# A change to a kernel

A Trainium2 kernel in Tile for eight cores. Each change is traced through the code before it is run; then its result is given, and at the end why.

## The inputs

From the reference program:

~~~python
D_MODEL = 1024
BATCH = 1
SEQ = 512
DEPTH = 2
GRID_W = 64
CTX_LEN = 256
HEAD_DIM = 64
N_GROUPS = 4
GROUP_W = D_MODEL // N_GROUPS
A_HEADS = GROUP_W // HEAD_DIM
A_KV_HEADS = A_HEADS // 2
A_WINDOW = 128
BLK = 128
CONV_CH = GROUP_W
CONV_K = 31
C_HEADS = GROUP_W // HEAD_DIM
C_QK_DIM = HEAD_DIM // 2
C_V_DIM = HEAD_DIM
D_HEADS = GROUP_W // HEAD_DIM
NA_KH = 8
NA_KW = 16
FFN_HIDDEN = -(-8 * D_MODEL // (3 * 256)) * 256
PROJ_SIZES = (A_HEADS * HEAD_DIM, A_KV_HEADS * HEAD_DIM, A_KV_HEADS * HEAD_DIM,
              2 * CONV_CH,
              C_HEADS * 2 * C_QK_DIM, C_HEADS * 2 * C_QK_DIM, C_HEADS * C_V_DIM,
              D_HEADS * HEAD_DIM, D_HEADS * HEAD_DIM, D_HEADS * HEAD_DIM)
IN_WIDTH = sum(PROJ_SIZES)
SPLIT_IDX = tuple(int(v) for v in np.cumsum(PROJ_SIZES)[:-1])
MIX_WIDTH = A_HEADS * HEAD_DIM + CONV_CH + C_HEADS * C_V_DIM + D_HEADS * HEAD_DIM
ROPE_BASE = 10000.0
EPS = 1e-6
NEG_INF = -1e30
_drawn_inputs = setup_float32
def setup_float32(seed: int = 0) -> dict:
    key = jax.random.key(0)
    ks = jax.random.split(key, 25)
    nrm = lambda k, shape, s: jax.random.normal(k, shape, jnp.float32) * s
    D, F = D_MODEL, FFN_HIDDEN
    return {
        'x': nrm(ks[0], (BATCH, SEQ, D), 1.0),
        'c': nrm(ks[1], (BATCH, D), 1.0),
        'ctx': nrm(ks[2], (BATCH, CTX_LEN, D), 1.0),
        'c_ctx': nrm(ks[3], (D,), 1.0),
        'norm1_g': 1.0 + nrm(ks[4], (DEPTH, D), 0.1),
        'norm2_g': 1.0 + nrm(ks[5], (DEPTH, D), 0.1),
        'w_ada': nrm(ks[6], (DEPTH, D, 6 * D), 0.5 * D ** -0.5),
        'b_ada': nrm(ks[7], (DEPTH, 6 * D), 0.02),
        'w_in': nrm(ks[8], (DEPTH, D, IN_WIDTH), D ** -0.5),
        'w_out': nrm(ks[9], (DEPTH, MIX_WIDTH, D), MIX_WIDTH ** -0.5),
        'attn_sink': nrm(ks[10], (DEPTH, A_HEADS), 1.0),
        'conv_w': nrm(ks[11], (DEPTH, CONV_K, 1, CONV_CH), CONV_K ** -0.5),
        'conv_b': nrm(ks[12], (DEPTH, CONV_CH), 0.02),
        'conv_ln_g': 1.0 + nrm(ks[13], (DEPTH, CONV_CH), 0.1),
        'conv_ln_b': nrm(ks[14], (DEPTH, CONV_CH), 0.02),
        'diff_lq1': nrm(ks[15], (DEPTH, C_QK_DIM), 0.1),
        'diff_lk1': nrm(ks[16], (DEPTH, C_QK_DIM), 0.1),
        'diff_lq2': nrm(ks[17], (DEPTH, C_QK_DIM), 0.1),
        'diff_lk2': nrm(ks[18], (DEPTH, C_QK_DIM), 0.1),
        'diff_subln_g': 1.0 + nrm(ks[19], (DEPTH, C_V_DIM), 0.1),
        'na_rpb': nrm(ks[20], (DEPTH, D_HEADS, 2 * NA_KH - 1, 2 * NA_KW - 1), 0.1),
        'w_gate': nrm(ks[21], (DEPTH, D, F), D ** -0.5),
        'w_up': nrm(ks[22], (DEPTH, D, F), D ** -0.5),
        'w_down': nrm(ks[23], (DEPTH, F, D), F ** -0.5),
        'final_g': 1.0 + nrm(ks[24], (D,), 0.1),
    }
def setup_float32(seed=0):
    import zlib
    import numpy as np
    out = dict(_drawn_inputs(seed))
    spreads = {}
    factors = {'norm1_g': 2.672,
     'attn_sink': 64.0,
     'conv_b': 8.0,
     'conv_ln_g': 3.744,
     'conv_ln_b': 8.0,
     'diff_lq1': 8.0,
     'diff_lk1': 8.0,
     'diff_lq2': 8.0,
     'diff_lk2': 7.139,
     'diff_subln_g': 3.607,
     'na_rpb': 8.0}
    for name, (base, spread) in spreads.items():
        noise = np.random.default_rng([zlib.crc32(name.encode()), seed]).standard_normal(out[name].shape)
        drawn = base * np.exp(spread * noise) if base else spread * noise
        out[name] = __import__('jax').numpy.asarray(drawn.astype(out[name].dtype))
    for name, factor in factors.items():
        out[name] = (out[name] * factor).astype(out[name].dtype)
    return out
def setup_inputs():
    return {k: jnp.asarray(v).astype(jnp.bfloat16) for k, v in setup_float32(0).items()}
~~~

## The kernel

This version passes the check below. Parts that the changes do not touch are left out, as marked.

~~~python
import math
from contextlib import ExitStack
import ml_dtypes
import numpy as np
import concourse.bass as bass
from concourse import mybir
BF = mybir.dt.bfloat16
F32 = mybir.dt.float32
AF = mybir.ActivationFunctionType
ALU = mybir.AluOpType
AX = mybir.AxisListType
ALLC = ("core_a", "core_b", "hbm")
# ... lines 13 to 32 left out
def _consts():
# ... lines 34 to 68 left out
    addc = np.concatenate([add1.reshape(2, 128, 896), add2.reshape(2, 128, 896)], axis=2)
# ... lines 70 to 86 left out
def kernel(tc, ins, outs):
    nc = tc.nc
    V, A, T, G, SP = nc.vector, nc.scalar, nc.tensor, nc.gpsimd, nc.sync
    C = {k: nc.inline_tensor(v, name=f"tab_{k}") for k, v in _consts().items()}
    with ExitStack() as es:
        P = es.enter_context(tc.sbuf_pool(name="persist", bufs=1))
        W = es.enter_context(tc.sbuf_pool(name="work", bufs=2))
        PB = es.enter_context(tc.psum_pool(name="psb", bufs=3))
        PQ = es.enter_context(tc.psum_pool(name="pss", bufs=2))
        def big(name, dt=F32, n=1024):
            return PB.tile([128, n], dt, name=name, tag="big")
        def small(name, dt=F32, n=512):
            return PQ.tile([128, n], dt, name=name, tag="small")
        def mm(out, lhsT, rhs, start, stop):
            T.matmul(out, lhsT=lhsT, rhs=rhs, start=start, stop=stop)
# ... lines 102 to 106 left out
        def run(*gens):
            for g in gens:
                for _ in g:
                    pass
        rows = P.tile([128, 128], BF, name="rows")
# ... lines 112 to 124 left out
        A.dma_start(out=rows[0:8, :], in_=ins["c"].rearrange("o (k p) -> (o k) p", p=128))
        A.dma_start(out=rows[8:16, :], in_=ins["c_ctx"].rearrange("(k p) -> k p", p=128))
# ... lines 127 to 131 left out
            t = P.tile([128, 8, 768], BF, name=f"wada{l}", tag="wada")
# ... lines 133 to 138 left out
        wada0, _ = load_ada(0)
        load_x(SP, 1)
        off = dict(c=0, cc=8, n1=16, n2=32, fg=48, cb=56, lg=60, lb=64)
        G.dma_start(out=rows[16:32, :], in_=ins["norm1_g"].rearrange("l (k p) -> (l k) p", p=128))
        G.dma_start(out=brow[:], in_=ins["b_ada"].rearrange("l (k p) -> (l k) p", p=128))
        G.dma_start(out=rpb[:], in_=ins["na_rpb"].rearrange("l o r c -> l (o r c)").partition_broadcast(64))
        def load_rows():
            G.dma_start(out=rows[32:48, :], in_=ins["norm2_g"].rearrange("l (k p) -> (l k) p", p=128))
            G.dma_start(out=rows[48:56, :], in_=ins["final_g"].rearrange("(k p) -> k p", p=128))
            for nm, ap in (("cb", ins["conv_b"]), ("lg", ins["conv_ln_g"]), ("lb", ins["conv_ln_b"])):
                G.dma_start(out=rows[off[nm] : off[nm] + 4, :], in_=ap.rearrange("l (k p) -> (l k) p", p=128))
        for q, nm in enumerate(("diff_lq1", "diff_lk1", "diff_lq2", "diff_lk2")):
            G.dma_start(out=lqk[:, q, :], in_=ins[nm].rearrange("l f -> (l f)").partition_broadcast(128))
        def load_small():
            for l in range(2):
                G.dma_start(out=cw31[:, 32 * l : 32 * l + 32], in_=ins["conv_w"][l, :, 0, :])
            G.dma_start(out=sink[:], in_=ins["attn_sink"].rearrange("l o -> (l o)").partition_broadcast(128))
            for l in range(2):
                G.dma_start(out=subg[64:128, l : l + 1], in_=ins["diff_subln_g"][l].rearrange("(p o) -> p o", o=1))
# ... lines 158 to 183 left out
        def load_wo(l):
            src = ins["w_out"][l]
            wo[l] = P.tile([128, 10, 1024], BF, name=f"wo_{l}", tag="wo")
            return [
                SP.dma_start(out=wo[l][:, 8:10, :], in_=src[256:512].rearrange("(t p) f -> p t f", p=128)),
                SP.dma_start(out=wo[l][0:64, 4:8, :], in_=src[768:1024].rearrange("(t p) f -> p t f", p=64)),
                SP.dma_start(out=wo[l][0:64, 0:4, :], in_=src[0:256].rearrange("(t p) f -> p t f", p=64)),
                SP.dma_start(out=wo[l][64:128, 0:4, :], in_=src[512:768].rearrange("(t p) f -> p t f", p=64)),
            ]
        def load_ffn(l):
            wg[l] = P.tile([128, 8, 352], BF, name=f"wg_{l}", tag="wg")
            wu[l] = P.tile([128, 8, 352], BF, name=f"wu_{l}", tag="wu")
            wd[l] = P.tile([128, 3, 1024], BF, name=f"wd_{l}", tag="wd")
            return [
                SP.dma_start(out=wg[l][:], in_=ins["w_gate"][l].rearrange("(k p) f -> p k f", p=128)),
                SP.dma_start(out=wu[l][:], in_=ins["w_up"][l].rearrange("(k p) f -> p k f", p=128)),
                SP.dma_start(out=wd[l][:, 0:2, :], in_=ins["w_down"][l, 0:256].rearrange("(t p) f -> p t f", p=128)),
                SP.dma_start(out=wd[l][0:96, 2, :], in_=ins["w_down"][l, 256:352]),
            ]
        rope = P.tile([128, 2048], BF, name="rope")
        addc = P.tile([128, 2, 14, 64], BF, name="addc")
# ... lines 205 to 211 left out
        def load_addc():
            SP.dma_start(
                out=addc[:].rearrange("p a b c -> p (a b c)"),
                in_=C["addc"][bass.ds(b, 1)].rearrange("o p f -> (o p) f"),
# ... lines 216 to 220 left out
        ident = misc[:, 0:128]
# ... lines 222 to 236 left out
        G.memset(zeros[:], 0.0)
# ... lines 238 to 243 left out
        A.preload_act_table_set("natural_log_exp_and_others")
        warm = small("warm")
        for _ in range(20):
            mm(warm[:, 0:128], ones_d[:], ones_d[:], True, True)
        def spin(ps, n):
            for _ in range(n):
                mm(ps[:, 0:448], ones_d[:], misc[:, 0:448], True, True)
# ... lines 251 to 256 left out
        G.memset(KA[64:65, :], 1.0)
        G.memset(KC[32:33, :], 1.0)
# ... lines 259 to 264 left out
        def rsqrt(out, in_, scale=1.0):
            p0, n = in_.start_partition(), in_.shape[0]
            A.activation(out, in_, AF.Ln, bias=epsc[p0 : p0 + n, :], scale=scale)
            A.activation(out, out, AF.Exp, scale=-0.5)
        def sigmoid(out, in_):
            p0, n = in_.start_partition(), in_.shape[0]
            q0, m = out.start_partition(), out.shape[0]
            A.activation(out, in_, AF.Relu, bias=limc[p0 : p0 + n, :])
            A.activation(out, out, AF.Exp, scale=-1.0, bias=limc[q0 : q0 + m, :])
            A.activation(out, out, AF.Ln, bias=1.0)
            A.activation(out, out, AF.Exp, scale=-1.0)
# ... lines 276 to 285 left out
        vec = P.tile([128, 68], F32, name="vec")
        pv0 = small("pv0", BF, 1024)
        T.transpose(pv0[:, 0:16], rows[0:16, :], ident[0:16, 0:16])
        V.tensor_copy(vec[:, 0:16], pv0[:, 0:16])
        vcol = lambda nm, i, n=8: vec[:, off[nm] + i : off[nm] + i + n]
        scv = P.tile([128, 8, 2], BF, name="scv")
        e1 = W.tile([128, 16], F32, name="e1", bufs=1)
# ... lines 293 to 299 stand in the diff
                for k in range(8):
# ... lines 301 to 307 stand in the diff
            a, z = ((0, 16), (16, 48))[q]
            V.tensor_tensor(
                mods[l][:, a:z, :], mr[l][q][:].rearrange("p r (j s) -> p (r j) s", s=2),
                bada[:, l, a:z].unsqueeze(2).to_broadcast([128, z - a, 2]), ALU.add,
            )
            V.scalar_tensor_tensor(
                gains[l][:, q], mods[l][:, 24 * q + 8 : 24 * q + 16, :], 1.0,
                vcol(("n1", "n2")[q], 8 * l).unsqueeze(2).to_broadcast([128, 8, 2]), ALU.add, ALU.mult,
# ... lines 316 to 319 left out
        def square(c, t, act):
            o = ssq[:, 2 * c + t : 2 * c + t + 1]
            junk = W.tile([128, 1024], BF, name="junka" if act else "junkv", tag="t2k", bufs=3)
            if act:
                A.activation(junk[:], xr[c][:, t, :], AF.Square, accum_out=o)
            else:
                V.scalar_tensor_tensor(junk[:], xr[c][:, t, :], 1.0, xr[c][:, t, :], ALU.mult, ALU.mult, accum_out=o)
        def rnorm(c):
            rsqrt(rr6[:, 2 * c : 2 * c + 2], ssq[:, 2 * c : 2 * c + 2], scale=1.0 / 1024)
        def diags(c, eng):
            dg = W.tile([128, 2, 2, 128], BF, name="dg")
            for t in range(2):
                r = rr6[:, 2 * c + t : 2 * c + t + 1]
                eng.tensor_scalar(dg[:, t, 0, :], ident, r, None, op0=ALU.mult)
                if eng is V:
                    V.scalar_tensor_tensor(dg[:, t, 1, :], ident, r, dg[:, t, 0, :], ALU.mult, ALU.subtract)
                else:
                    df = W.tile([128, 128], F32, name="df", tag="t1k", bufs=8)
                    eng.tensor_scalar(df[:], ident, r, None, op0=ALU.mult)
                    eng.tensor_tensor(dg[:, t, 1, :], df[:], dg[:, t, 0, :], ALU.subtract)
            return dg
        def xpose(c, dg):
            out = []
            for n, a in ((4, 0), (2, 4), (2, 6)) if c == 1 else ((4, 0), (4, 4)):
                ps = (small if n == 2 else big)(f"px{c}{a}")
                for k in range(n):
                    for t in range(2):
                        for hl in range(2):
                            o = 256 * k + 128 * t
                            f = 128 * (a + k)
                            mm(ps[:, o : o + 128], xr[c][:, t, f : f + 128], dg[:, t, hl, :], hl == 0, hl == 1)
                out += [ps[:, 256 * k : 256 * k + 256] for k in range(n)]
            return out
        def modulate0(c, px, eng):
            s = int(c == 2)
            for k in range(4) if eng is V else range(4, 8):
                g, m = gains[0][:, 0, k, s : s + 1], mods[0][:, k, s : s + 1]
                if eng is A:
                    A.activation(H0[c][:, k, :], px[k], AF.Identity, bias=m, scale=g)
                else:
                    V.tensor_scalar(H0[c][:, k, :], px[k], g, m, op0=ALU.mult, op1=ALU.add)
# ... lines 361 to 363 left out
        e_tab = [[None, None], [None, None]]
# ... lines 365 to 367 left out
        def bias_rows():
            for l in range(2):
                src = rpb[:, l, :]
                rev = bass.AP(src.tensor, src.offset + 464, [list(src.ap[0]), [-1, 465]])
                for w, ap in ((0, rev), (1, src)):
                    A.mul(brep[:, 48 + 465 * (2 * l + w) : 513 + 465 * (2 * l + w)], ap, colc[0:64, 1:2])
                yield
# ... lines 375 to 381 stand in the diff
                    base = bscr[:]
                    SP.dma_start(
                        out=e_tab[l][w][64 * pb : 64 * pb + 64],
# ... lines 385 to 392 stand in the diff
        sg = P.tile([128, 2], F32, name="sg")
        diag = [P.tile([128, 8, 128], BF, name=f"diag{l}") for l in range(2)]
        def scalars():
            G.tensor_scalar(psink[:], sink[:], colc[:, 0:1], colc[:, 2:3], op0=ALU.mult, op1=ALU.subtract)
            G.tensor_scalar(nsink[:], psink[:], -1.0, None, op0=ALU.mult)
            pr = W.tile([128, 2, 2, 32], F32, name="lqkp", bufs=1)
            lv = lqk[:].rearrange("p q (l f) -> p q l f", l=2)
            G.tensor_tensor(pr[:, 0], lv[:, 0], lv[:, 1], ALU.mult)
            G.tensor_tensor(pr[:, 1], lv[:, 2], lv[:, 3], ALU.mult)
            yield
            sm = W.tile([128, 2, 2], F32, name="lsum", bufs=1)
            V.tensor_reduce(sm[:], pr[:], axis=AX.X, op=ALU.add)
            A.activation(sm[:], sm[:], AF.Exp)
            for l in range(2):
                li = 0.8 - 0.6 * math.exp(-0.3 * l)
                G.tensor_tensor(coef[:, l : l + 1], sm[:, 1, l : l + 1], sm[:, 0, l : l + 1], ALU.subtract)
                G.tensor_scalar(coef[:, l : l + 1], coef[:, l : l + 1], -li, colc[:, 1:2], op0=ALU.add, op1=ALU.mult)
                G.tensor_scalar(coef[:, l : l + 1], coef[:, l : l + 1], colc[:, 0:1], None, op0=ALU.add)
                G.tensor_scalar(sg[64:128, l : l + 1], subg[64:128, l : l + 1], 1.0 - li, None, op0=ALU.mult)
            yield
        def conv_diag(l):
            wr = W.tile([31, 128], BF, name="wr")
            G.tensor_tensor(
# ... lines 416 to 421 stand in the diff
            A.copy(cwt[:], pw[:, 0:8])
            G.tensor_tensor(
# ... lines 424 to 429 stand in the diff
            pxv = px[:, 0:768].rearrange("p (k t) -> p k t", k=8)
            for k in range(8):
                T.transpose(pxv[:, k, :], xin[:, 128 * k : 128 * k + 128], ident[0:96, 0:96])
            V.tensor_copy(xT[:], pxv)
        def strm(c):
            return int(c == 2)
        def norm_stats(cols):
# ... lines 437 to 439 left out
            pm = small("pnorm")
            for q in range(2):
                A.activation(sq[:, 4 * q : 4 * q + 4, 0:n], xT[:, 4 * q : 4 * q + 4, a:z], AF.Square)
                for k in range(4 * q, 4 * q + 4):
                    mm(pm[:, 0:n], ones_d[:], sq[:, k, 0:n], k == 0, k == 7)
            r = W.tile([128, 96], F32, name="rn")
            rsqrt(r[:, 0:n], pm[:, 0:n])
# ... lines 447 to 451 left out
        def norm_gather(l, n, chunks, dsts, keys):
# ... lines 453 to 455 left out
            for i, c in enumerate(chunks):
# ... lines 457 to 459 left out
                V.tensor_tensor(hs[:], xgs[i][:], mods[l][:, 24 * n : 24 * n + 8, s : s + 1].to_broadcast([128, 8, 32]), ALU.add)
                send(keys[i], dsts[i][:].rearrange("p k (r t) -> p k r t", r=8), hs[:], repeat="R p k t -> S p k R t")
        def fold(ap, nch):
            if len(ap.shape) == 2:
                return ap[:, 0 : 256 * nch].rearrange("p (c s t) -> p c s t", s=8, t=32)
            return ap.rearrange("p s (c t) -> p c s t", t=32)
        def proj(w, c, H, name):
            ps = small(name)
            for k in range(8):
                mm(ps[:, 0:256], w[:, k, :], H[:, k, :], k == 0, k == 7)
            return ps
        def proj_c(l, c, H, st):
            s = slice(256 * c, 256 * c + 256)
            ps = (big if l == 0 and c == 0 else small)(f"p2{c}")
            for k in range(8):
                mm(ps[:, 0:256], w2[l][:, k, :], H[:, k, :], k == 0, k == 7)
# ... lines 476 to 478 left out
            A.copy(raw2[:, s], ps[:, 0:256])
            yield
            if c < 2:
                mm(ps[0:64, 256:512], perm2[0:64, :], raw2[0:64, s], True, True)
# ... lines 483 to 486 left out
                G.tensor_tensor(KC[0:32, s], ta[32:64], tb[32:64], ALU.add)
                V.tensor_tensor(QC[0:32, s], ta[0:32], tb[0:32], ALU.add)
# ... lines 489 to 492 left out
            yield
# ... lines 494 to 497 left out
        def glu_out(nch, st):
            ge, raw2 = st["ge"], st["raw2"]
            G.tensor_tensor(rep0[0:32, 15:527], ge[64:96, 0:512], raw2[64:96, 0:512], ALU.mult)
            if nch == 3:
                G.tensor_tensor(rep0[0:32, 559:815], ge[64:96, 512:768], raw2[64:96, 512:768], ALU.mult)
        def proj_a(l, c, H, st):
            s = slice(256 * c, 256 * c + 256)
            ps = proj(w1[l], c, H, f"p1{c}")
            if c < 2:
                raw1 = W.tile([128, 256], BF, name="raw1")
                A.copy(raw1[:], ps[:, 0:256])
                yield
                mm(ps[:, 256:512], perm1, raw1[:], True, True)
                ta1 = W.tile([128, 256], F32, name="ta1", tag="t1k", bufs=8)
                tb1 = W.tile([128, 256], F32, name="tb1", tag="t1k", bufs=8)
                V.tensor_tensor(ta1[:], ps[:, 0:256], rope[:, 256 * c : 256 * c + 256], ALU.mult)
                V.tensor_tensor(tb1[:], ps[:, 256:512], rope[:, 512 + 256 * c : 768 + 256 * c], ALU.mult)
                G.tensor_tensor(KA[0:64, s], ta1[0:64], tb1[0:64], ALU.add)
                V.tensor_tensor(QA[0:64, s], ta1[64:128], tb1[64:128], ALU.add)
            else:
                A.copy(KA[0:64, s], ps[0:64, 0:256])
                if l == 0:
                    A.mul(QA[0:64, s], ps[64:128, 0:256], 0.125)
            yield
        def proj_v(l, c, H):
            ps = small(f"pv{c}")
            for t in range(2):
                for k in range(8):
                    mm(ps[:, 128 * t : 128 * t + 128], H[:, k, 128 * t : 128 * t + 128], wv[l][:, k, :], k == 0, k == 7)
            pvw = ps[:, 0:256].rearrange("p (t w f) -> p t w f", t=2, w=2)
            A.copy(VA[:, 2 * c : 2 * c + 2, 0:64], pvw[:, :, 0, :])
            A.mul(VC[:, 2 * c : 2 * c + 2, 64:128], pvw[:, :, 1, :], coef[:, l : l + 1])
        def conv_rep(l, q_ctx):
            n = 828 if q_ctx else 540
            px = big("px")
            for j in range(4):
                mm(px[32 * j : 32 * j + 32, 0:512], ident[0:32, 0:32], rep0[0:32, j : j + 512], True, True)
                mm(px[32 * j : 32 * j + 32, 512:n], ident[0:32, 0:32], rep0[0:32, 512 + j : n + j], True, True)
            A.copy(rep[:, 0:n], px[:, 0:n])
        def conv_out(l, q_ctx, nch):
            cs = W.tile([128, 8, 32 * nch], BF, name=f"cs{l}", tag="t15", bufs=7)
            for i, (a, n) in enumerate(((0, 512), (544, 256)) if q_ctx else ((0, 512),)):
                pc = small("pc")
                for g in range(8):
                    mm(pc[:, 0:n], diag[l][:, g, :], rep[:, a + 4 * g : a + 4 * g + n], g == 0, g == 7)
                V.tensor_copy(fold(cs[:], nch)[:, 2 * i : 2 * i + n // 256], pc[:, 0:n].rearrange("p (c s t) -> p c s t", s=8, t=32))
                yield
            send(f"cr{l}", cr[l][:], cs[:], rearrange="R p S f -> S p R f")
            yield
        def conv_norm(l, nt, st):
            pcv = small("pcv")
            for ct in range(2):
                for r in range(4):
                    mm(pcv[:, nt * ct : nt * ct + nt], ident, cr[l][:, 4 * ct + r, :], r == 0, r == 3)
            cx = W.tile([128, 2, nt], BF, name=f"cx{l}", bufs=1, tag="cx")
            for ct in range(2):
                V.tensor_scalar(cx[:, ct, :], pcv[:, nt * ct : nt * ct + nt], vcol("cb", 2 * l + ct, 1), None, op0=ALU.add)
            yield
            pmu = small("pmu")
            for ct in range(2):
                mm(pmu[:, 0:nt], ones_c[:], cx[:, ct, :], ct == 0, ct == 1)
            cd = W.tile([128, 2, nt], F32, name=f"cd{l}", bufs=1, tag="cd")
            V.tensor_tensor(cd[:], cx[:], pmu[:, 0:nt].unsqueeze(1).to_broadcast([128, 2, nt]), ALU.subtract)
            csq = W.tile([128, 2, nt], BF, name=f"csq{l}", bufs=1, tag="csq")
            A.activation(csq[:], cd[:], AF.Square)
            yield
            pvr = small("pvr")
            for ct in range(2):
                mm(pvr[:, 0:nt], ones_c[:], csq[:, ct, :], ct == 0, ct == 1)
            rr = W.tile([128, nt], F32, name=f"rr{l}", bufs=1, tag="rr")
            rsqrt(rr[:], pvr[:, 0:nt])
            V.tensor_tensor(cd[:], cd[:], rr[:].unsqueeze(1).to_broadcast([128, 2, nt]), ALU.mult)
            for ct in range(2):
                V.tensor_scalar(
                    cd[:, ct, :], cd[:, ct, :], vcol("lg", 2 * l + ct, 1), vcol("lb", 2 * l + ct, 1), op0=ALU.mult, op1=ALU.add
                )
            ce = W.tile([128, 2, nt], F32, name=f"ce{l}", bufs=1, tag="ce")
            sigmoid(ce[:], cd[:])
            yc = W.tile([128, 2, nt], BF, name=f"yc{l}", bufs=1, tag="yc")
            V.tensor_tensor(yc[:], cd[:], ce[:], ALU.mult)
            st["yc"] = yc
            yield
        KQ = ((KA, QA, 64), (KC, QC, 32))
        def att_max(l, which, q_ctx, st):
            K, Q, d = KQ[which]
            nmx = W.tile([128, 6], F32, name=f"nmx{which}")
            st[which] = nmx
            for t in range(4):
                ps = big("s")
                q = Q[:, 128 * t : 128 * t + 128]
                mm(ps[:, 0:512], q, K[:, 0:512], True, which == 1)
                if which == 0:
                    mm(ps[:, 0:512].rearrange("p (a f) -> p a f", a=8), ident, e_tab[l][1][:, 6 - 2 * t : 14 - 2 * t, :], False, True)
                mm(ps[:, 512:768], q, K[:, 512:768], True, True)
                V.tensor_reduce(nmx[:, t : t + 1], ps[:, 0:768], axis=AX.X, op=ALU.max, negate=True)
                yield
            if q_ctx:
                ps = small("sc")
                for t in range(2):
                    mm(ps[:, 256 * t : 256 * t + 256], Q[:, 512 + 128 * t : 640 + 128 * t], K[:, 512:768], True, True)
                V.tensor_reduce(nmx[:, 4:6], ps[:].rearrange("p (a f) -> p a f", a=2), axis=AX.X, op=ALU.max, negate=True)
            yield
        def att_aug(l, which, q_ctx, st):
            K, Q, d = KQ[which]
            nq, w = 6 if q_ctx else 4, 2 - which
            nmx = st[which]
            nmb = W.tile([128, 6, w], BF, name=f"nmb{which}")
            if which == 0:
                V.tensor_scalar(nmb[:, 0:nq, 0], nmx[:, 0:nq], nsink[:, l : l + 1], None, op0=ALU.min)
                A.activation(nmb[:, 0:nq, 1], nmb[:, 0:nq, 0], AF.Exp, bias=psink[:, l : l + 1])
            else:
                V.tensor_copy(nmb[:, 0:nq, 0], nmx[:, 0:nq])
            yield
# ... lines 611 to 623 stand in the diff
                    kt = 2 * kp + u
                    o = ps[:, 512 * u : 512 * u + 512]
                    bias = which == 0 and kt < 4
# ... lines 627 to 651 stand in the diff
            if which == 0:
                mm(po[:, 0:512], selrow[64:66, :], QA[64:66, 0:512], False, True)
            if q_ctx:
                for u in range(2):
                    mm(po[:, 512:768], Vt[:, 4 + u, :], PTc[:, u, :], u == 0, which == 1 and u == 1)
                if which == 0:
                    mm(po[:, 512:768], selrow[64:66, :], QA[64:66, 512:768], False, True)
            yield
            o, d = (0, 64) if which == 0 else (64, 0)
            rd = W.tile([128, 768], F32, name="rd", tag="rd", bufs=1)
            A.activation(rd[o : o + 64, 0:n], po[d : d + 64, 0:n], AF.Ln)
            A.activation(rd[o : o + 64, 0:n], rd[o : o + 64, 0:n], AF.Exp, scale=-1.0)
            out = fold(ys[o : o + 64], nch)
            num, den = fold(po[o : o + 64], nch), fold(rd[o : o + 64], nch)
            V.tensor_tensor(out, num, den, ALU.mult)
            yield
        def subln(l, nt):
            yp = yr[l][:].rearrange("p (q u) f -> p q u f", u=2)
            oc = W.tile([128, 4, nt], F32, name=f"oc{l}", tag="t15", bufs=7)
            V.tensor_tensor(oc[64:128], yp[64:128, :, 0, :], yp[64:128, :, 1, :], ALU.add)
            oq = W.tile([128, 4, nt], BF, name=f"oq{l}", bufs=1, tag="oq")
            V.tensor_tensor(oq[64:128], oc[64:128], oc[64:128], ALU.mult)
            yield
            pn = small("pn")
            mm(pn[64:128, 0 : 4 * nt], ones_h[64:128, :], oq[64:128].rearrange("p a f -> p (a f)"), True, True)
            rh = W.tile([128, 4 * nt], F32, name=f"rh{l}", tag="t15", bufs=7)
            rsqrt(rh[64:128, :], pn[64:128, 0 : 4 * nt])
            V.scalar_tensor_tensor(
                yp[64:128, :, 0, :], oc[64:128], sg[64:128, l : l + 1],
                rh[64:128, :].rearrange("p (a f) -> p a f", a=4), ALU.mult, ALU.mult,
            )
# ... lines 683 to 689 stand in the diff
            def part(m, ts):
                o = 512 * (m // 4) + nt * (m % 4)
                for t in ts:
                    kk = 64 if 4 <= t < 8 else 128
                    rhs = yc[:, t - 8, :] if t >= 8 else yr[l][0:kk, 2 * (t - 4) + 1, :] if t >= 4 else yr[l][:, 2 * t, :]
                    mm(pw[:, o : o + nt], wo[l][0:kk, t, 128 * m : 128 * m + 128], rhs, False, t == 3 and m % 4 == 3)
# ... lines 696 to 703 stand in the diff
                    V.tensor_tensor(
                        tmp[:, :, a:z], pv4[:, :, a:z],
                        mods[l][:, g0 + 4 * hf : g0 + 4 * hf + 4, s : s + 1].to_broadcast([128, 4, z - a]), ALU.mult,
                    )
                xs = xT[:, 4 * hf : 4 * hf + 4, 0:nt]
                V.tensor_tensor(xs, xs, tmp[:, :, 0:nt], ALU.add)
        def mixer_send(l, H, st):
            q_ctx = l == 0
            nch = 3 if q_ctx else 2
            nt = 32 * nch
            if l:
                G.memset(QC[32:33, :], 0.0)
                G.memset(QA[64:66, :], 0.0)
                for c in range(2):
                    gc, ga = proj_c(l, c, H[c], st), proj_a(l, c, H[c], st)
                    next(gc), next(ga), next(gc), next(ga)
                    proj_v(l, c, H[c])
                run(proj_c(l, 2, H[2], st))
            mc = att_max(l, 1, q_ctx, st)
            next(mc)
            next(mc)
# ... lines 725 to 789 stand in the diff
        def gate_up(l, H, wait=0):
            hT = W.tile([128, 3, 256], BF, name="hT", tag="t15", bufs=7)
            pg = big("pg")
            pu = small("pu")
            spin(pg, wait)
            for j, w in ((0, wg[l]), (1, wu[l])):
                for t in range(2):
                    for k in range(8):
                        o = 512 * j + 256 * t
                        mm(pg[:, o : o + 256], w[:, k, 128 * t : 128 * t + 128], H[:, k, :], k == 0, k == 7)
            for j, w in ((0, wg[l]), (1, wu[l])):
                for k in range(8):
                    mm(pu[0:96, 256 * j : 256 * j + 256], w[:, k, 256:352], H[:, k, :], k == 0, k == 7)
# ... lines 803 to 810 left out
        def down(l, c, hT):
            snd = W.tile([128, 8, 8, 32], BF, name="snd", tag="snd")
            for q in range(2):
                ps = big("dn")
                for m in range(4 * q, 4 * q + 4):
                    for t in range(3):
                        kk = 128 if t < 2 else 96
                        o = 256 * (m % 4)
                        mm(ps[:, o : o + 256], wd[l][0:kk, t, 128 * m : 128 * m + 128], hT[0:kk, t, :], t == 0, t == 2)
                f = V.tensor_copy if q == 0 else A.copy
# ... lines 821 to 826 left out
        def collect(l, c):
            pa = small("pa")
            for r in range(8):
                mm(pa[:, 0:256], ident, rcv[l][c][:, r].rearrange("p m t -> p (m t)"), r == 0, r == 7)
# ... lines 831 to 837 left out
            V.tensor_tensor(xs, xs, tmp[:], ALU.add)
        bias_pad()
        square(0, 1, False)
        square(0, 0, True)
        sigmoid(e1[:], vec[:, 0:16])
        rnorm(0)
        G.tensor_tensor(
            scv[:].rearrange("p k s -> p s k"), e1[:].rearrange("p (s k) -> p s k", s=2),
            vec[:, 0:16].rearrange("p (s k) -> p s k", s=2), ALU.mult,
        )
        sent = ada(0, 0, wada0)
        load_core()
        G.tensor_copy(colc[:], core[:, 128:132])
# ... lines 851 to 859 left out
        pv1 = small("pv1", BF, 1024)
        T.transpose(pv1[:, 0:32], rows[0:32, :], ident[0:32, 0:32])
        T.transpose(pv1[:, 128:224], brow[:], ident[0:96, 0:96])
        dg = diags(0, V)
        px0 = xpose(0, dg)
        V.tensor_copy(vec[:, 16:32], pv1[:, 16:32])
        V.tensor_copy(bada[:].rearrange("p a b -> p (a b)"), pv1[:, 128:224])
# ... lines 867 to 889 stand in the diff
        st0 = {}
        c0 = proj_c(0, 0, H0[0], st0)
        next(c0)
        rnorm(2)
        run(scal)
# ... lines 895 to 900 stand in the diff
        next(a0)
        px2 = xpose(2, dg)
        next(c1)
        modulate0(2, px2, V)
        modulate0(2, px2, A)
        a1 = proj_a(0, 1, H0[1], st0)
# ... lines 907 to 919 stand in the diff
        H1 = [P.tile([128, 8, 256], BF, name=f"H1_{c}", tag=f"r{10 + c}") for c in range(3)]
        names = ["mr10", "mr11", "cr1", "yc1", "ya1"]
        names += [f"h2{l}{c}" for l in range(2) for c in range(3 - l)]
        names += [f"d{l}{c}" for l in range(2) for c in range(3 - l)] + [f"h1{c}" for c in range(3)]
        cmB = tc.collective(
            replica_groups=GROUPS, sems=len(names),
            shared_outs=[mr[1][0][:], mr[1][1][:], cr[1][:], yr[1][:]] + [t[:] for t in H2[0] + H2[1] + rcv[0] + rcv[1] + H1],
# ... lines 927 to 929 left out
        mixer_finish(0, st0)
# ... lines 931 to 939 left out
        load_wo(1)
# ... lines 941 to 944 left out
        ada(1, 0, wada1)
        collect(0, 0)
        down(0, 2, own[2])
        ada(1, 1, wada1)
# ... lines 949 to 952 left out
        bias_add(1)
# ... lines 954 to 956 left out
        load_ffn(1)
# ... lines 958 to 965 left out
        with tc.collective(replica_groups=GROUPS, sems=2, shared_outs=[og[:]], stream="out") as co:
            for c in range(2):
# ... lines 968 to 972 left out
                pf = small("pf", BF, 1024)
                for k in range(8):
                    T.transpose(pf[0:32, 128 * k : 128 * k + 128], xf[:, k, :], ident)
                of = W.tile([64, 1024], BF, name="of", tag="t2k", bufs=3)
                o = slice(32 * c, 32 * c + 32)
                V.tensor_copy(of[o, :], pf[0:32, :])
                inc = co.remote_dma_broadcast_einops(og[o], of[o], remote_sem=co.sems[c], repeat="R p f -> S p R f")
                co.wait_inc(co.sems[c], inc, acquire=[og[o]])
# ... lines 981 to 984 left out
~~~

## The check

Each version is built for the chip and then run in the instruction-level simulator with its race detector on. The run must end, and the outputs must be finite and agree with the reference within bounds. A version can fail by a data race, a semaphore race, a deadlock, NaN or inf, wrong values, a read of memory that it has not written, or a refusal by the build. The simulator fills memory that was never written with NaN and refuses most reads of bytes that still belong to an earlier tile. Tile gives a tile its slot at its first write; tiles of one tag take their slots in the order in which the code first writes them, while other ready work may be reordered; a deadlock over slots is found when the kernel is built.

## Change 1, to the kernel above

~~~diff
--- before.py
+++ after.py
@@ -293,7 +293,7 @@
         mods = [P.tile([128, 48, 2], F32, name=f"mods{l}") for l in range(2)]
         gains = [P.tile([128, 2, 8, 2], F32, name=f"gains{l}") for l in range(2)]
         bada = P.tile([128, 2, 48], F32, name="bada")
-        def ada(l, q, wt):
+        def ada(l, q, wt, copy=A.copy):
             pm = small(f"pm{l}{q}")
             j0, n = 2 * q, 2 + 2 * q
             for j in range(n):
@@ -301,7 +301,7 @@
                     o = 128 * (j0 + j)
                     mm(pm[:, 2 * j : 2 * j + 2], wt[:, k, o : o + 128], scv[:, k, :], k == 0, k == 7)
             ms = W.tile([128, 8], F32, name="ms")
-            done = A.copy(ms[:, 0 : 2 * n], pm[:, 0 : 2 * n])
+            done = copy(ms[:, 0 : 2 * n], pm[:, 0 : 2 * n])
             send(f"mr{l}{q}", mr[l][q][:], ms[:, 0 : 2 * n], repeat="R p f -> S p R f")
             return done
         def ada_finish(l, q):
@@ -375,7 +375,7 @@
         def bias_write():
             SP.dma_start(out=bscr[:], in_=brep[:])
         def bias_read(l):
-            for w in range(2):
+            for w in (1, 0):
                 e_tab[l][w] = P.tile([128, 14, 64], BF, name=f"e{l}_{w}", tag=f"e{w}")
                 for pb in range(2):
                     o = 48 + 465 * (2 * l + w) + 31 * (1 - pb) + 15
@@ -385,8 +385,8 @@
                         in_=bass.AP(base.tensor, base.offset + o, [[PITCH - 1, 64], [31, 14], [1, 64]]),
                     )
         def bias_add(l):
-            for w in range(2):
-                V.tensor_tensor(e_tab[l][w][:], e_tab[l][w][:], addc[:, w], ALU.add)
+            for w in (1, 0):
+                G.tensor_tensor(e_tab[l][w][:], e_tab[l][w][:], addc[:, w], ALU.add)
         nsink = P.tile([128, 2], F32, name="nsink")
         psink = P.tile([128, 2], F32, name="psink")
         coef = P.tile([128, 2], F32, name="coef")
@@ -416,6 +416,7 @@
                 wr[:].rearrange("p (j c) -> p j c", j=4), tapm[0:31].rearrange("p (j c) -> p j c", j=4),
                 cw31[:, 32 * l : 32 * l + 32].unsqueeze(1).to_broadcast([31, 4, 32]), ALU.mult,
             )
+            yield
             pw = small(f"pcw{l}")
             mm(pw[:, 0:8], wr[:], tapg[0:31], True, True)
             cwt = W.tile([128, 8], BF, name="cwt")
@@ -424,6 +425,7 @@
                 diag[l][:], cmask.unsqueeze(1).to_broadcast([128, 8, 128]),
                 cwt[:].unsqueeze(2).to_broadcast([128, 8, 128]), ALU.mult,
             )
+            yield
         xT = P.tile([128, 8, 96], F32, name="xT")
         def own_tokens():
             px = small("pxo", BF, 1024)
@@ -611,13 +613,13 @@
             pt = small("mt", BF, 1024)
             for t in range(nq):
                 T.transpose(pt[d : d + w, 128 * t : 128 * t + 128], nmb[:, t, :], ident)
-            st["aug", which] = A.copy(Q[d : d + w, 0 : 128 * nq], pt[d : d + w, 0 : 128 * nq])
+            st["aug", which] = (V.tensor_copy if which == 0 else A.copy)(Q[d : d + w, 0 : 128 * nq], pt[d : d + w, 0 : 128 * nq])
             yield
         def att_exp(l, which, q_ctx, st):
             K, Q, d = KQ[which]
             if "PT" not in st:
-                st["PT"] = P.tile([128, 2, 6, 512], BF, name=f"PT{l}", tag="wada")
-            PT = st["PT"][:, which]
+                st["PT"] = [P.tile([128, 2, 2, 512], BF, name=f"PT{l}{q}", tag=f"r{q}") for q in range(3)]
+            PT = st["PT"]
             for kp in range(3):
                 ps = big("st")
                 for u in range(2):
@@ -627,25 +629,25 @@
                     mm(o, K[:, 128 * kt : 128 * kt + 128], Q[:, 0:512], True, not bias)
                     if bias:
                         mm(o.rearrange("p (a f) -> p a f", a=8), ident, e_tab[l][0][:, 6 - 2 * kt : 14 - 2 * kt, :], False, True)
-                A.activation(PT[:, 2 * kp : 2 * kp + 2, :].rearrange("p a f -> p (a f)"), ps[:], AF.Exp)
+                A.activation(PT[kp][:, which].rearrange("p a f -> p (a f)"), ps[:], AF.Exp)
                 yield
             PTc = None
             if q_ctx:
                 PTc = W.tile([128, 2, 256], BF, name="PTc")
-                ps = small("stc")
+                ps = big("stc")
                 for u in range(2):
                     mm(ps[:, 256 * u : 256 * u + 256], K[:, 512 + 128 * u : 640 + 128 * u], Q[:, 512:768], True, True)
-                A.activation(PTc[:].rearrange("p a f -> p (a f)"), ps[:], AF.Exp)
+                A.activation(PTc[:].rearrange("p a f -> p (a f)"), ps[:, 0:512], AF.Exp)
             st["P", which] = (PT, PTc)
             yield
         def att_pv(l, which, q_ctx, ys, st):
-            PT = st["PT"][:, which]
+            PT = st["PT"]
             Vt = (VA, VC)[which]
             nch = 3 if q_ctx else 2
             n = 256 * nch
             po = big("po")
             for kt in range(6):
-                mm(po[:, 0:512], Vt[:, kt, :], PT[:, kt, :], kt == 0, which == 1 and kt == 5)
+                mm(po[:, 0:512], Vt[:, kt, :], PT[kt // 2][:, which, kt % 2, :], kt == 0, which == 1 and kt == 5)
             if which == 1:
                 yield
             PTc = st["P", which][1]
@@ -683,7 +685,7 @@
             yield
         def out_proj(l, nt, st):
             nch = nt // 32
-            pw, yc = st["pw"], st["yc"]
+            pw, yc = big("pw"), st["yc"]
             g0 = 16
             for hf in range(2):
                 mm(pw[:, 512 * hf : 512 * hf + 4 * nt], zeros[:], misc[:, 0 : 4 * nt], True, False)
@@ -696,8 +698,9 @@
             for m in range(8):
                 part(m, (8, 9))
             for hf in range(2):
-                for m in range(4 * hf, 4 * hf + 4):
-                    part(m, (4, 5, 6, 7, 0, 1, 2, 3))
+                for ts in ((4, 5, 6, 7), (0, 1, 2, 3)):
+                    for m in range(4 * hf, 4 * hf + 4):
+                        part(m, ts)
                 pv4 = pw[:, 512 * hf : 512 * hf + 4 * nt].rearrange("p (m t) -> p m t", t=nt)
                 tmp = W.tile([128, 4, 96], F32, name="rtmp", tag="t15", bufs=7)
                 for a, z, s in [(0, 64, 0)] + ([(64, 96, 1)] if nt > 64 else []):
@@ -725,65 +728,58 @@
             next(mc)
             if l == 0:
                 proj_v(l, 1, H[1])
-                ada(0, 1, wada0)
-            run(proj_a(l, 2, H[2], st))
+            next(mc)
             next(mc)
             glu(st, 512 if l == 0 else 0, 256 * nch)
+            glu_out(nch, st)
+            run(proj_a(l, 2, H[2], st))
             if l == 0:
-                bias_add(0)
-            next(mc)
-            proj_v(l, 2, H[2])
+                next(st["cd"])
             ma, ec, gc, ga = att_max(l, 0, q_ctx, st), att_exp(l, 1, q_ctx, st), att_aug(l, 1, q_ctx, st), att_aug(l, 0, q_ctx, st)
-            glu_out(nch, st)
             next(gc)
             next(ma)
-            if l == 0:
-                conv_diag(0)
+            next(ma)
             next(gc)
             next(ma)
+            conv_rep(l, q_ctx)
             next(ec)
-            conv_rep(l, q_ctx)
             next(ma)
             next(ec)
             next(ma)
-            next(ec)
-            if l == 0:
-                pv2 = small("pv2", BF, 1024)
-                T.transpose(pv2[:, 0:68], rows[0:68, :], ident[0:68, 0:68])
-                A.copy(vec[:, 32:68], pv2[:, 32:68])
-            next(ma)
             next(ga)
             next(ec)
+            next(ec)
+            co, ea = conv_out(l, q_ctx, nch), att_exp(l, 0, q_ctx, st)
+            next(ga)
+            next(co)
             ys = W.tile([128, 8, nt], BF, name=f"ys{l}", tag="t15", bufs=7)
             pv = att_pv(l, 1, q_ctx, ys, st)
-            next(pv)
-            next(ga)
-            next(pv)
-            co, ea = conv_out(l, q_ctx, nch), att_exp(l, 0, q_ctx, st)
             next(ea)
-            next(co)
+            proj_v(l, 2, H[2])
             next(ea)
             next(pv)
+            next(pv)
+            next(pv)
+            next(ea)
+            run(co)
             send(f"yc{l}", yr[l][64:128], ys[64:128], rearrange="R p S f -> S p R f")
-            run(co)
             run(ea)
             cn, sn = conv_norm(l, nt, st), subln(l, nt)
             pv = att_pv(l, 0, q_ctx, ys, st)
             next(pv)
+            next(sn)
             next(cn)
-            next(sn)
+            next(cn)
+            if l == 0:
+                ada(0, 1, wada0, V.tensor_copy)
             next(pv)
             send(f"ya{l}", yr[l][0:64], ys[0:64], rearrange="R p S f -> S p R f")
-            st["pw"] = big("pw")
-            spin(st["pw"], 3)
-            next(cn)
             next(sn)
-            spin(st["pw"], 4)
             next(cn)
             if l == 0:
                 own_tokens()
                 ada_finish(0, 1)
-            spin(st["pw"], 4)
+            spin(small("spin"), 7)
             return st
         def mixer_finish(l, st):
             out_proj(l, 96 if l == 0 else 64, st)
@@ -867,23 +863,19 @@
         square(1, 0, True)
         square(1, 1, False)
         br = bias_rows()
+        rnorm(1)
         next(br)
-        rnorm(1)
+        next(br)
         dg = diags(1, V)
         px1 = xpose(1, dg)
         scal = scalars()
         next(scal)
-        run(br)
         load_ada2(0, wada0)
         load_own()
-        bias_write()
-        bias_read(0)
-        load_wo(0)
-        load_ffn(0)
         ada_finish(0, 0)
-        square(2, 0, True)
         modulate0(0, px0, V)
         modulate0(0, px0, A)
+        square(2, 0, True)
         square(2, 1, False)
         modulate0(1, px1, A)
         modulate0(1, px1, V)
@@ -895,6 +887,11 @@
         dg = diags(2, V)
         a0 = proj_a(0, 0, H0[0], st0)
         next(a0)
+        run(br)
+        bias_write()
+        bias_read(0)
+        load_wo(0)
+        load_ffn(0)
         next(c0)
         c1 = proj_c(0, 1, H0[1], st0)
         next(c1)
@@ -907,13 +904,19 @@
         next(a1)
         proj_v(0, 0, H0[0])
         next(a1)
+        pv2 = small("pv2", BF, 1024)
+        T.transpose(pv2[:, 0:68], rows[0:68, :], ident[0:68, 0:68])
+        A.copy(vec[:, 32:68], pv2[:, 32:68])
         c2 = proj_c(0, 2, H0[2], st0)
         next(c2)
         next(c2)
+        st0["cd"] = conv_diag(0)
+        next(st0["cd"])
+        bias_add(0)
         glu(st0, 0, 512)
         mixer_send(0, H0, st0)
         bias_read(1)
-        conv_diag(1)
+        run(conv_diag(1))
         cmA.__exit__(None, None, None)
         H2 = [[P.tile([128, 8, 256], BF, name=f"H2_{l}{c}", tag=f"r{3 * l + c}") for c in range(3 - l)] for l in range(2)]
         rcv = [[P.tile([128, 8, 8, 32], BF, name=f"rcv{l}{c}", tag=f"r{5 + 3 * l + c}") for c in range(3 - l)] for l in range(2)]
~~~

### Trace

1. Hunks in order.
 - `ada` takes `copy=`, which evacuates `pm` (small) into `ms`.
 - `bias_read` and `bias_add` walk w as 1, 0. The add moves from V to G (tags e0, e1, `addc`).
 - `conv_diag` becomes a generator with two yields.
 - `att_aug` uses V for which 0.
 - PT changes from one `[128,2,6,512]` tile on tag wada to three `[128,2,2,512]` tiles on r0, r1, r2. `stc` moves to tag big.
 - `att_pv` reads the new PT.
 - `out_proj` allocates `pw` itself and its order of t and m changes.
 - `mixer_send` is reordered. `ada(0,1)` moves late, and pv2 and conv_diag(0) partly leave it.
 - In the main body, `br`, `rnorm(1)`, `square(2,..)`, bias_write/read and the wo/ffn loads move. pv2, `st0["cd"]` and `bias_add(0)` are added.

2. `copy=V.tensor_copy` reads fp32 PSUM and writes the fp32 SBUF tile `ms`. VectorE may read PSUM, so this is legal. The slice is 2n = 8 columns for q = 1, and `ms` is 8 wide. The printed callers ignore the returned handle.

3. Bias on G: `e_tab` and `addc` are SBUF bf16 tiles, so GpSimd touches no PSUM. Is `addc` loaded before the earlier `bias_add(0)`? The call of `load_addc` is in left-out lines. None is printed between line 860 and the old use inside `mixer_send`, and the passing code needed it before that use, so it lies earlier than line 860. The same argument covers `load_small` (cw31) for the moved `wr` and `load_rows` for the moved pv2. `bias_read(0)` is traced before `bias_add(0)`, and `bias_write` comes after `run(br)`. `br` yields once per layer: two `next` calls fill both halves of `brep`, and `run(br)` ends the generator.

4. `conv_diag(0)`: the first next builds `wr`. The second, `next(st["cd"])` under `l == 0`, builds pw, cwt and `diag[0]` and stops at the final yield. `diag[0]` is first read by `next(co)`, later. `run(conv_diag(1))` exhausts the other one. No body is skipped.

5. Generator counts in `mixer_send`.
 - mc: two printed nexts, one as the hunk's first context line, one added and one context make five, giving t0 to t3 and `sc`. So nmx columns 4:6 exist before `gc` copies six.
 - ma: t0, t1, (gc), t2, (conv_rep, ec), t3, (ec), sc: five, all before `next(ga)`.
 - ec: kp0, kp1, kp2, then PTc: four.
 - ga: two, both before the first `next(ea)`.
 - ea: kp0, kp1, kp2, and `run(ea)` for PTc.
 - pv with which 1: three yields, three nexts. Its `st["P",1]` was set by the fourth ec.
 - pv with which 0: two. cn: three. sn: two. co: one plus run.
 No stage is left undone.

6. Do reads precede their writers? `run(proj_a(l,2))` fills KA and QA columns 512:768 before `ma`. `proj_v(l,2)` fills VA and VC tiles 4 and 5 before the first `next(pv)`. `glu_out` follows both `glu` parts, and `conv_rep` follows `glu_out`. vec 32:68 is written before `conv_norm` and `ada_finish(0,1)`. `ada(0,1)` and its send precede `ada_finish(0,1)`, and `cmA` is still open then.

7. PT indexing: kp writes `PT[kp][:, which]`, 2 × 512 = 1024 columns, matching ps. `att_pv` reads `PT[kt // 2][:, which, kt % 2, :]`: kt 0 gives tile 0 half 0, kt 3 gives tile 1 half 1, kt 5 gives tile 2 half 1. This matches kt = 2kp+u. Each tile takes 2·2·512·2 = 4096 bytes per partition, equal to `H2` at 8·256·2 = 4096, so the r slots do not grow.

8. Can r0 to r2 deadlock in layer 0? The holders before PT0 are in left-out lines; H0 is a possible one. If H0[c] held r{c}, then H0[0] and H0[1] have their last reads before `ec` writes tiles 0 and 1. H0[2] would be read later, by `proj_v(0,2)`, while ec kp2 wants r2. Between them the bigs are kp2 `st`, `stc` and ea kp0 `st`: three, which fits bufs=3, since the kp1 tile is freed by an exp ahead of kp2. The smalls between are `mt` of which 0 and `pc`, both evacuated by V. So `proj_v` can reach PE without the blocked ACT exp, H0[2] is released, and kp2 goes on. No cycle follows under that layout; the actual tags are not printed.

9. After layer 0, `H2_00`, `H2_01` and `H2_02` take r0 to r2 once `att_pv` of both kinds has read PT0, which is traced before `cmB`. In layer 1, PT1 takes the same slots while `cmB` is open. Could a peer still write H2[0] there? The likely users of H2[0] are the gather and the layer 0 gate/up, whose calls are in left-out lines. Once that data has been received and read, no printed sender targets it again. Whether the collective's exit counts as an access to `shared_outs` is not printed, so this remains the least certain point, without a shown failure.

10. wada: with PT gone, `wada0` lives until the late `ada(0,1)`. The layer 1 load of tag wada waits for that release, and nothing printed before `ada(0,1)` depends on `wada1`.

11. PSUM: `stc` writes columns 0:512 of a 1024-wide tile and reads exactly those, so the unwritten bank is not read. `out_proj` opens each bank with the zero matmul, start True over 4·nt = 384 columns. The Trainium skill's PSUM page says such a start clears the bits of the whole bank for the written quadrants; later parts all use start False. Reordering t over m keeps every sum, and stop still falls on t 3, m % 4 = 3, the last one. `spin(small("spin"), 7)` writes 448 of 512 columns and nothing reads them, as with `warm`.

12. `att_aug` for which 0 on V: PSUM bf16 in, QA rows 64:66 out, partition start 64 on both sides. Reading bf16 PSUM is legal at element alignment. Consumers of `st["aug", which]` are not printed.

13. The moves of `square(2,..)`, `rnorm(1)` and the SP loads: `rnorm(2)` still follows both squares of chunk 2, and `rnorm(1)` follows those of chunk 1. The wo and ffn tiles are read much later. The swapped order of sends cr0 and yc0 is the same on all cores, and each send carries its own key.

14. Weighing: no printed line yields a wrong value, an unwritten read or an illegal operand. The riskiest new access is PT on r0 to r2. In layer 0 it is closed conditionally, by `proj_v(l, 2, H[2])` being issuable with three bigs and V-evacuated smalls. In layer 1 it rests on H2[0] having no later printed user. The remaining doubt would be a slot deadlock. A pass is expected.

Verdict before the run: it passes the check (chance of passing: 80 in 100).

### Result

The version passed the check.

## Why change 1 passed

A near version deadlocked:

~~~text
concourse.bass_interp.DeadlockException: Deadlock detected!
Tile PT0_795 (needed by I-799, InstActivation from kernel.py::630) is waiting for a slot of tag 'wada' of pool 'persist' (bufs=1); all of that tag's slots are held by wada0_125.
Tile s_838 (needed by I-839, InstMatmult from kernel.py::101) is waiting for a slot of tag 'big' of pool 'psb' (bufs=3); all of that tag's slots are held by px_800, st_796, st_815.
Tile e1_0_1067 (needed by I-1068, InstDMACopy from kernel.py::383) is waiting for a slot of tag 'e0' of pool 'persist' (bufs=1); all of that tag's slots are held by e0_0_563.
[cut]
~~~

From that version to this one (the hunks that bear on the fault; 11 others are left out):

~~~diff
--- before.py
+++ after.py
@@ -612,11 +614,11 @@
             for t in range(nq):
                 T.transpose(pt[d : d + w, 128 * t : 128 * t + 128], nmb[:, t, :], ident)
-            st["aug", which] = A.copy(Q[d : d + w, 0 : 128 * nq], pt[d : d + w, 0 : 128 * nq])
+            st["aug", which] = (V.tensor_copy if which == 0 else A.copy)(Q[d : d + w, 0 : 128 * nq], pt[d : d + w, 0 : 128 * nq])
             yield
         def att_exp(l, which, q_ctx, st):
             K, Q, d = KQ[which]
             if "PT" not in st:
-                st["PT"] = P.tile([128, 2, 6, 512], BF, name=f"PT{l}", tag="wada")
-            PT = st["PT"][:, which]
+                st["PT"] = [P.tile([128, 2, 2, 512], BF, name=f"PT{l}{q}", tag=f"r{q}") for q in range(3)]
+            PT = st["PT"]
             for kp in range(3):
                 ps = big("st")
@@ -628,5 +630,5 @@
                     if bias:
                         mm(o.rearrange("p (a f) -> p a f", a=8), ident, e_tab[l][0][:, 6 - 2 * kt : 14 - 2 * kt, :], False, True)
-                A.activation(PT[:, 2 * kp : 2 * kp + 2, :].rearrange("p a f -> p (a f)"), ps[:], AF.Exp)
+                A.activation(PT[kp][:, which].rearrange("p a f -> p (a f)"), ps[:], AF.Exp)
                 yield
             PTc = None
@@ -732,50 +735,44 @@
             run(proj_a(l, 2, H[2], st))
             if l == 0:
-                conv_diag(0)
-                bias_add(0)
+                next(st["cd"])
             ma, ec, gc, ga = att_max(l, 0, q_ctx, st), att_exp(l, 1, q_ctx, st), att_aug(l, 1, q_ctx, st), att_aug(l, 0, q_ctx, st)
             next(gc)
             next(ma)
+            next(ma)
             next(gc)
             next(ma)
+            conv_rep(l, q_ctx)
             next(ec)
-            conv_rep(l, q_ctx)
             next(ma)
             next(ec)
-            proj_v(l, 2, H[2])
-            next(ma)
-            next(ec)
-            if l == 0:
-                ada(0, 1, wada0)
-            if l == 0:
-                pv2 = small("pv2", BF, 1024)
-                T.transpose(pv2[:, 0:68], rows[0:68, :], ident[0:68, 0:68])
-                A.copy(vec[:, 32:68], pv2[:, 32:68])
             next(ma)
             next(ga)
             next(ec)
+            next(ec)
+            co, ea = conv_out(l, q_ctx, nch), att_exp(l, 0, q_ctx, st)
             next(ga)
+            next(co)
             ys = W.tile([128, 8, nt], BF, name=f"ys{l}", tag="t15", bufs=7)
             pv = att_pv(l, 1, q_ctx, ys, st)
-            co, ea = conv_out(l, q_ctx, nch), att_exp(l, 0, q_ctx, st)
             next(ea)
+            proj_v(l, 2, H[2])
             next(ea)
             next(pv)
             next(pv)
-            next(co)
+            next(pv)
             next(ea)
             run(co)
-            next(pv)
             send(f"yc{l}", yr[l][64:128], ys[64:128], rearrange="R p S f -> S p R f")
             run(ea)
             cn, sn = conv_norm(l, nt, st), subln(l, nt)
-            next(cn)
             pv = att_pv(l, 0, q_ctx, ys, st)
             next(pv)
+            next(sn)
             next(cn)
-            next(sn)
+            next(cn)
+            if l == 0:
+                ada(0, 1, wada0, V.tensor_copy)
             next(pv)
             send(f"ya{l}", yr[l][0:64], ys[0:64], rearrange="R p S f -> S p R f")
-            spin(small("spin"), 12)
             next(sn)
             next(cn)
~~~

The easiest place to break was the slot for `PT`. The passing version moves `ada(0, 1, wada0, V.tensor_copy)` behind every `att_exp` stage of layer 0, so `wada0` keeps its readers until then. It is safe because `PT` has left that tag: `st["PT"] = [P.tile([128, 2, 2, 512], BF, name=f"PT{l}{q}", tag=f"r{q}") for q in range(3)]`.

The near version kept `tag="wada"` in a `bufs=1` pool, while its `ada(0, 1, wada0)` already stood after the first stages of `ec`. The message names the result: `PT0_795`, needed by activation I-799, waits for `wada0_125`. That exp cannot drain `st_796`. `px_800` and `st_815` hold the other two `big` slots, and their drains are ScalarE work issued after I-799. So `s_838` finds no slot. The matmuls of `ada`, written after it, never release `wada0`; that last link is likely, since the output is cut there. The wait of `e1_0_1067` on `e0_0_563` looks like a consequence.

In the kernel before the change the same tag was safe because `ada(0, 1, wada0)` came before the first `next(ec)`.

The check's text says that a tile takes its slot at its first write, and the message shows that the one slot of `wada` is still held. That a slot passes on only after its holder's last reader is how Tile releases a tile. The near version is refused at build, so no program reaches a chip.

The trace in hindsight. Steps 8 and 10 decided it: step 10 saw that, with `PT` gone from `wada`, the late `ada(0,1)` holds back only the layer 1 load of that tag, and step 8 found no cycle on r0 to r2. Step 2 is false in "The printed callers ignore the returned handle": `sent = ada(0, 0, wada0)` keeps it, though that call still uses the default `A.copy`. Step 5's counts recount correctly (mc five, ma five, ec four, pv three), as do 4096 bytes in step 7 and, for layer 0, 384 columns in step 11; in layer 1 `nt` is 64 and 4·nt is 256. Step 6's "fills KA and QA columns 512:768" also holds only in layer 0, since `if l == 0:` guards the write of `QA` for chunk 2; layer 1 does not read those columns of `QA`. Step 8's assumption that H0[c] holds r{c}, step 3's load order and step 9's exit of the collective rest on left-out lines. The pass settles the slot doubts of steps 8 and 9 for the build and simulator.

To carry over. When the last reader of a tile in a single-slot tag is moved later, check that no other tile of that tag is first written before it, and whether the blocked writer also holds PSUM slots that the reader's path needs.
